# A change to a kernel

A Trainium2 kernel in raw Bass. Each change is traced through the code before it is run; then its result is given, and at the end why.

## The inputs

From the reference program:

~~~python
D_MODEL = 1024
BATCH = 1
SEQ = 256
DEPTH = 2
DEC_BATCH = 8
DEC_SEQ = 1
PAST_LEN = 2048
PAGE_SIZE = 128
D_CONV = D_MODEL // 2
CONV_W = 3
RET_HEADS = 4
RET_DK = 128
RET_DV = 128
D_RET = RET_HEADS * RET_DK
RET_CHUNK = 128
ROPE_BASE = 10000.0
D_FF = 3584
N_EXPERTS = 8
TOP_K = 2
D_EXPERT = 3584
D_PLE = 256
EPS = 1e-6
N_IN = 3 * D_CONV + 4 * D_RET + 2 * D_MODEL
N_DENSE = (DEPTH + 1) // 2
N_MOE = DEPTH // 2
kernel_name = "hybrid_conv_retention_moe_decoder_step"
_drawn_inputs = setup_inputs
def setup_inputs(seed: int = 0) -> dict:
    key = jax.random.key(seed)
    ks = jax.random.split(key, 32)
    f32 = jnp.float32
    nrm = lambda k, shape, scale: jax.random.normal(k, shape, f32) * scale
    gain = lambda k, shape: 1.0 + 0.02 * jax.random.normal(k, shape, f32)
    return {
        "x_prompt": nrm(ks[0], (BATCH, SEQ, D_MODEL), 1.0),
        "x_sample": nrm(ks[1], (DEC_BATCH, DEC_SEQ, D_MODEL), 1.0),
        "state_conv": nrm(ks[2], (DEPTH, DEC_BATCH, CONV_W - 1, D_CONV), 1.0),
        "state_ret": nrm(ks[3], (DEPTH, DEC_BATCH, RET_HEADS, RET_DK, RET_DV), 0.1),
        "p_prompt": nrm(ks[4], (DEPTH, BATCH, SEQ, D_PLE), 1.0),
        "p_sample": nrm(ks[5], (DEPTH, DEC_BATCH, DEC_SEQ, D_PLE), 1.0),
        "norm_mix_g": gain(ks[6], (DEPTH, D_MODEL)),
        "w_in": nrm(ks[7], (DEPTH, D_MODEL, N_IN), D_MODEL ** -0.5),
        "conv_w": nrm(ks[8], (DEPTH, CONV_W, D_CONV), CONV_W ** -0.5),
        "w_conv_out": nrm(ks[9], (DEPTH, D_CONV, D_MODEL), D_CONV ** -0.5),
        "w_ret_out": nrm(ks[10], (DEPTH, RET_HEADS * RET_DV, D_MODEL), (RET_HEADS * RET_DV) ** -0.5),
        "w_o": nrm(ks[11], (DEPTH, D_MODEL, D_MODEL), D_MODEL ** -0.5),
        "norm_ffn_g": gain(ks[12], (DEPTH, D_MODEL)),
        "w_dense_gu": nrm(ks[13], (N_DENSE, D_MODEL, 2 * D_FF), D_MODEL ** -0.5),
        "w_dense_down": nrm(ks[14], (N_DENSE, D_FF, D_MODEL), D_FF ** -0.5),
        "w_router": nrm(ks[15], (N_MOE, D_MODEL, N_EXPERTS), D_MODEL ** -0.5),
        "w_exp_gu": nrm(ks[16], (N_MOE, N_EXPERTS, D_MODEL, 2 * D_EXPERT), D_MODEL ** -0.5),
        "w_exp_down": nrm(ks[17], (N_MOE, N_EXPERTS, D_EXPERT, D_MODEL), D_EXPERT ** -0.5),
        "norm_ple_g": gain(ks[18], (DEPTH, D_MODEL)),
        "w_ple": nrm(ks[19], (DEPTH, D_PLE, D_MODEL), D_PLE ** -0.5),
        "w_ple_gate": nrm(ks[20], (DEPTH, D_MODEL, D_MODEL), D_MODEL ** -0.5),
        "norm_final_g": gain(ks[21], (D_MODEL,)),
    }
def setup_inputs(seed=0):
    import zlib
    import numpy as np
    out = dict(_drawn_inputs(seed))
    spreads = {}
    factors = {'norm_ple_g': 5.186, 'norm_final_g': 2.73}
    for name, (base, spread) in spreads.items():
        noise = np.random.default_rng([zlib.crc32(name.encode()), seed]).standard_normal(out[name].shape)
        drawn = base * np.exp(spread * noise) if base else spread * noise
        out[name] = __import__('jax').numpy.asarray(drawn.astype(out[name].dtype))
    for name, factor in factors.items():
        out[name] = (out[name] * factor).astype(out[name].dtype)
    return out
~~~

## The kernel

This version passes the check below. Parts that the changes do not touch are left out, as marked.

~~~python
import numpy as np
import concourse.bass as bass
from concourse import mybir
from contextlib import ExitStack
D = 1024
SEQ = 256
NB = 8
T = SEQ + NB
KT = D // 128
DC = 512
NH = 4
DK = 128
DR = NH * DK
# ... lines 14 to 20 left out
CH = 2048
RAW, CAST = 6, 3
AHEAD = 2
RING = 3
C_ID, C_ONE, C_CENT = 0, 128, 256
# ... lines 26 to 33 stand in the diff
def constants():
    c = np.zeros((128, NCONST), np.float32)
    c[:, C_ID:C_ID + 128] = np.eye(128)
    c[:, C_ONE:C_ONE + 128] = 1.0
    c[:, C_CENT:C_CENT + 128] = np.eye(128) - 1.0 / DK
    half = DK // 2
    inv = (10000.0 ** (-np.arange(half) / half)).astype(np.float32)
    pos = np.concatenate([np.arange(SEQ), np.full(NB, PAST)]).astype(np.float32)
    ang = (pos[None, :] * inv[:, None]).astype(np.float32).astype(np.float64)
    c[:half, C_COS:C_COS + T] = np.cos(ang)
    c[half:, C_COS:C_COS + T] = np.cos(ang)
    c[:half, C_SIN:C_SIN + T] = np.sin(ang)
    c[half:, C_SIN:C_SIN + T] = -np.sin(ang)
    m = np.arange(128)[:, None]
    l = np.arange(SEQ)[None, :]
    s = DK ** -0.5
    for h in range(NH):
        lg = float(np.log(np.float32(GAMMA[h])))
        d = np.where(l >= m, np.exp(np.maximum(l - m, 0) * lg), 0.0) * s
# ... lines 53 to 59 stand in the diff
    return c
def chunk_bases():
    b, at = [], 0
    for l in range(DEPTH):
        s = {}
# ... lines 65 to 91 left out
GAIN = {0: 0, 3: 8, 1: 16, 4: 24, 2: 32, 5: 40, 6: 48}
CONVW = 56
def program(nc, A, O):
# ... lines 95 to 98 left out
    with es:
        def sb(name, shape, dt=F32):
            return es.enter_context(nc.sbuf_tensor(name, shape, dt))
        def sem(name):
            return es.enter_context(nc.semaphore(name))
        raw = sb("raw", [128, RAW, CH])
        whi = sb("whi", [128, CAST, CH], F32R)
        wlo = sb("wlo", [128, CAST, CH], F32R)
        x = sb("x", [128, KT, T])
        xh = sb("xh", [128, KT * T], F32R)
        xl = sb("xl", [128, KT * T], F32R)
        z = sb("z", [128, 28 * T])
        con = sb("con", [128, NCONST])
        idr = sb("idr", [128, 128], F32R)
        vec = sb("vec", [128, 80])
        cst = sb("cst", [128, DEPTH, 4, 16])
        ph = sb("ph", [128, 4, T], F32R)
        pl = sb("pl", [128, 4, T], F32R)
        ub = sb("ub", [128, 4, 2 + SEQ])
        us = sb("us", [128, 4, NB])
        cbt = sb("cbt", [128, 4, 18])
        rstd = sb("rstd", [128, T])
        sq = sb("sq", [128, T])
        sacc = sb("sacc", [128, T])
        FR = 28 * T
        fr_at = nc.sbuf_usable_end - FR * 4
        fr_at -= fr_at % 32
        fr = nc.alloc_sbuf_tensor_at("fr", [128, FR], F32R, offset=fr_at)
        scr = nc.alloc_sbuf_tensor_at("scr", [128, 20 * T], F32, offset=fr_at + 8 * T * 4)
        PS = es.enter_context(nc.psum_tensor("PS", [128, 8, 512], F32))
        ident = con[:, C_ID:C_ID + 128]
        ones = con[:, C_ONE:C_ONE + 128]
        centre = con[:, C_CENT:C_CENT + 128]
        cos = con[:, C_COS:C_COS + T]
# ... lines 133 to 139 stand in the diff
        zt = z[:, :].rearrange("p (t c) -> p t c", c=T)
        frt = fr[:, :].rearrange("p (t c) -> p t c", c=T)
        xht = xh[:, :].rearrange("p (t c) -> p t c", c=T)
        xlt = xl[:, :].rearrange("p (t c) -> p t c", c=T)
        xtok = z[0:TT, 0:3 * D].rearrange("p (t f) -> p t f", t=3)
        ptok = scr[0:TT, 0:3 * 512].rearrange("p (t f) -> p t f", t=3)
        vrow = z[0:56, 4608:4736]
        wrow = z[0:24, 5760:5888]
        crow = z[0:16, 4736:4736 + 1024].rearrange("p (l f) -> p l f", l=DEPTH)
        CBt, CCt, CHt = zt[:, 0:4, :], zt[:, 4:8, :], zt[:, 8:12, :]
        Qt, Kt, Vt, Gt = zt[:, 12:16, :], zt[:, 16:20, :], zt[:, 20:24, :], zt[:, 24:28, :]
# ... lines 151 to 158 stand in the diff
        diag = scr[0:TT, 1056:2112].rearrange("p (n c) -> p n c", c=TT)
        gdiag = scr[:, 0:1024].rearrange("p (k c) -> p k c", k=KT)
        frs = sb("frs", [TT, 3, 3])
        FIN_BANK = ((3, 4), (5, 6), (7, 0))
        gstat = scr[0:TT, 5184:5208].rearrange("p (a n) -> p a n", a=2)
        htok_h = fr[0:TT, 0:3072].rearrange("p (t f) -> p t f", t=3)
        htok_l = fr[0:TT, 3072:6144].rearrange("p (t f) -> p t f", t=3)
        actT_h, actT_l = fr[:, 6144:6656], fr[:, 6656:7168]
        gx = z[:, 3072:3072 + D]
        gh, gl = xh[:, 0:D], xl[:, 0:D]
        yh, yl = xh[:, D:2 * D], xl[:, D:2 * D]
        sel = ph[0:TT, 0:2, :].rearrange("p a t -> p (a t)")[:, 0:384].rearrange("p (i s) -> p i s", i=3)
        selT = pl[:, 0, :]
# ... lines 172 to 179 stand in the diff
        srs = sb("srs", [128, 1])
        passes = sb("passes", [1, 2], I32)
        idx = sb("idx", [TT, 3, 8], U32)
        raw_landed = [sem(f"raw_landed{i}") for i in range(RAW)]
# ... lines 184 to 187 left out
        tile_ready, tile_taken = sem("tile_ready"), sem("tile_taken")
# ... lines 189 to 198 left out
        rope_ready, bank3_ready, vT_ready, ktok_ready, vtok_ready = (
            sem("rope_ready"), sem("bank3_ready"), sem("vT_ready"), sem("ktok_ready"), sem("vtok_ready"))
# ... lines 201 to 205 left out
        o_ready, o_taken, os_taken, cent_ready, oc_ready, osq_ready, og_ready = (
            sem("o_ready"), sem("o_taken"), sem("os_taken"), sem("cent_ready"), sem("oc_ready"),
            sem("osq_ready"), sem("og_ready"))
# ... lines 209 to 231 left out
                                                       sem("lgT_done"), sem("count_ready"))
        sq_root = sb("sq_root", [128, T])
        nwt = sb("nwt", [128, T])
        epsb = sb("epsb", [128, 1])
# ... lines 236 to 241 stand in the diff
            if norm in (3, 6):
                return x_ready, 8 * (norm // 3 - 1) + j + 1
            base = {0: 1, 1: TB[0]["o"], 2: TB[0]["down1"], 4: TB[1]["o"]}[norm]
            return tile_taken, base + j + 1
# ... lines 246 to 287 left out
        def _(sp):
# ... lines 289 to 294 left out
            sp.dma_start(con[:, 0:256], A["constants"][:, 0:256]).then_inc(in_id, 16)
# ... lines 296 to 298 left out
            sp.dma_start(xtok[0:SEQ - 2 * TT, 2, :], xp[2 * TT:SEQ, :]).then_inc(in_x, 16)
            sp.dma_start(xtok[SEQ - 2 * TT:TT, 2, :], xs).then_inc(in_x, 16)
            def rows(w, nk):
                return w.rearrange("(k p) n -> p k n", p=128)[:, 0:nk, :]
            for l in range(DEPTH):
                b = CB[l]
                win = rows(A["w_in"][l], 8)
                if l == 0:
                    for i in range(14):
                        load(b["in"] + i, win[:, :, 256 * i:256 * i + 256])
                        if i == 1:
                            sp.dma_start(con[:, 256:], A["constants"][:, 256:]).then_inc(in_con, 16)
# ... lines 311 to 357 left out
            for i in range(3):
                for hf, half in enumerate((out_left, out_right)):
# ... lines 360 to 363 left out
                    else:
                        sp.dma_start(O["y_prompt"][0, 2 * TT:SEQ, cols], xtok[0:80, 2, cols]).then_inc(out_sent, 16)
# ... lines 366 to 368 left out
        def _(pool):
# ... lines 370 to 374 left out
            def squares(norm):
                tiles = {0: 5, 5: 5, 6: 6}.get(norm, KT)
                for j in range(tiles):
# ... lines 378 to 382 left out
                    else:
                        link(pool.tensor_tensor(sq[:, :], x[:, j, :], x[:, j, :], ALU.mult))
                        ins = pool.tensor_tensor(sacc[:, :], sacc[:, :], sq[:, :], ALU.add)
# ... lines 386 to 394 left out
            pool.dma_start(ptok[0:80, 2, :].rearrange("p (l f) -> p l f", l=2), pp[2 * TT:SEQ]).then_inc(in_p, 16)
# ... lines 396 to 400 left out
            for l in range(DEPTH):
# ... lines 402 to 415 left out
                pool.wait_ge(tile_taken, t["in"] + 12)
# ... lines 417 to 419 left out
                pool.tensor_tensor(ub[:, :, 2:2 + SEQ], CCt[:, :, 0:SEQ], CHt[:, :, 0:SEQ], ALU.mult).then_inc(u_ready, 1)
                pool.tensor_tensor(us[:, :, :], CCt[:, :, SEQ:T], CHt[:, :, SEQ:T], ALU.mult).then_inc(u_ready, 1)
# ... lines 422 to 426 left out
                pool.tensor_copy(cbt[:, :, 0:2], ub[:, :, SEQ:SEQ + 2]).then_inc(pad_done, 1)
                pool.tensor_copy(new[:, :, :, 0], old[:, :, :, 1]).then_inc(pad_done, 1)
                pool.tensor_copy(new[:, :, :, 1], us[:, :, :]).then_inc(pad_done, 1)
                pool.wait_ge(pad_done, 1 + 3 * (l + 1))
# ... lines 431 to 436 stand in the diff
                for h in range(NH):
                    r = 4 * l + h
                    pool.wait_ge(s_new, 2 * r + 2)
                    pool.dma_start(O["ret_sample"][l, :, h, :, :].rearrange("b d e -> d b e"),
                                   St[r % 2].rearrange("p (b e) -> p b e", b=8)).then_inc(s_sent[r % 2], 16)
                    if h + 2 < NH:
# ... lines 443 to 450 left out
                for j in range(KT):
                    pool.wait_ge(tile_taken, t["ret"] + j + 1)
# ... lines 453 to 463 left out
        def dense_act(act, cast, root, split_x):
            b, t = CB[0], TB[0]
            def pair(q, c, tile, turns=0):
                gb = ffn_tiles(q)[0]
                cast(c + AHEAD, turns)
                act.wait_ge(tile_taken, tile + 2 + 12 * turns)
                nc.scalar.activation(gb, gb, ACT.Silu).then_inc(f_silu, 1)
                cast(c + 1 + AHEAD, turns)
            def hi(q, pos, turns=0):
                act.wait_ge(f_act, 1 + q + 3 * turns)
                dst = frt[:, ds(turns * 6 + 2 * pos, 2), :]
                nc.scalar.activation(dst, ffn_tiles(q)[2], ACT.Copy).then_inc(f_hi, 1)
            for hf in range(2):
                c0 = b["ffn"] + 22 * hf
                t0 = t[f"gu{hf}"]
                if hf == 0:
                    cast(c0 + AHEAD)
                    root(1)
                    act.wait_ge(tile_taken, t0 + 2)
# ... lines 483 to 486 left out
                with act.Fori(0, 2) as it:
                    for q in range(3):
                        pair(7 * hf + 1 + q, c0 + 2 + 2 * q, t0 + 4 + 4 * q, it)
                        hi(7 * hf + q, q, it)
                hi(7 * hf + 6, 6)
                for i in range(8):
                    cast(c0 + 14 + i + AHEAD)
                    if hf == 1 and i > 0:
                        split_x(2, (i - 1,))
            split_x(2, (7,))
        def ple_act(act, cast, root, split_x, l, turns=0):
# ... lines 498 to 500 left out
            def sigmoids(i):
                for j in (2 * i, 2 * i + 1):
                    act.wait_ge(tile_taken, t["pg"] + j + 1)
                    nc.scalar.activation(zt[:, 8 + j, :], zt[:, 8 + j, :], ACT.Sigmoid).then_inc(psig, 1)
            for i in range(4):
# ... lines 506 to 509 left out
                if last and i == 1:
                    for k in range(KT):
                        nc.scalar.activation(gdiag[:, k, :], ident, ACT.Copy,
                                             scale=vec[:, GAIN[6] + k:GAIN[6] + k + 1]).then_inc(gdiag_done, 1)
# ... lines 514 to 522 left out
        def moe_act(act, cast, root, split_x):
            b = CB[1]["ffn"]
            act.wait_ge(in_wr, 16)
            nc.scalar.activation(wrh[:, :], wrr[:, :], ACT.Copy).then_inc(wr_hi, 1)
            act.wait_ge(logit_ready, 1)
            nc.scalar.activation(rt[:, 0:3], PS[0:TT, 7, 24:27], ACT.Sqrt, bias=epsb[0:TT, :],
                                 scale=1.0 / D).then_inc(route_act, 1)
            def token(i):
                act.wait_ge(tok_ready, 2 * i + 1)
                nc.scalar.activation(htok_h[:, i // 2, 512 * (i % 2):512 * (i % 2) + 512],
                                     PS[0:TT, 3 + i % 2, :], ACT.Copy).then_inc(tokh_done, 1)
# ... lines 534 to 537 left out
            def gathered(it):
                act.wait_ge(gath_ready, it * 2 + 1)
                nc.scalar.activation(gx[:, 0:512], PS[:, 5, :], ACT.Copy).then_inc(gx_left, 1)
            def turned(it):
                for i in range(2):
                    act.wait_ge(gT_ready, it * 2 + i + 1)
                    nc.scalar.activation(gh[:, 512 * i:512 * i + 512], PS[:, 5 + i, :], ACT.Copy).then_inc(gh_done, 1)
            def gate(m):
                act.wait_ge(g_ready, m + 1)
                nc.scalar.activation(sgm, PS[:, 2, :], ACT.Silu, scale=srs[:, 0:1]).then_inc(sg_done, 1)
            def hi(m):
                act.wait_ge(aT_ready, m + 1)
                nc.scalar.activation(actT_h, PS[:, 4, :], ACT.Copy).then_inc(aTh_done, 1)
            def outputs(it):
                act.wait_ge(y_ready, it + 1)
                for i in range(2):
                    nc.scalar.activation(yh[:, 512 * i:512 * i + 512], PS[:, i, :], ACT.Copy,
                                         scale=sgate[:, 0:1]).then_inc(yh_done, 1)
# ... lines 556 to 608 left out
        def _(act):
            def cast(c, turns=0):
# ... lines 611 to 613 left out
                nc.scalar.activation(whi[:, c % CAST, :], raw[:, c % RAW, :], ACT.Copy).then_inc(hi_done, 1)
            def split_x(norm, tiles=range(KT)):
                for j in tiles:
                    act.wait_ge(*x_at(norm, j))
                    nc.scalar.activation(xht[:, j, :], x[:, j, :], ACT.Copy,
                                         scale=vec[:, GAIN[norm] + j:GAIN[norm] + j + 1]).then_inc(xh_ready, 1)
            def root(norm):
# ... lines 621 to 624 left out
                nc.scalar.activation(sq_root[:, :], PS[:, 3, 0:T], ACT.Sqrt, bias=epsb[:, :],
                                     scale=1.0 / D).then_inc(root_ready, 1)
# ... lines 627 to 633 left out
            nc.scalar.activation(idr[:, :], ident, ACT.Copy).then_inc(idr_done, 1)
            act.wait_ge(eps_done, 1)
            act.wait_ge(tile_taken, 1)
# ... lines 637 to 640 left out
            for l in range(DEPTH):
# ... lines 642 to 645 left out
                for i in range(1, 14):
                    cast(b["in"] + i + AHEAD)
                    if l == 0 and i == 2:
                        act.wait_ge(p_ready, 1)
                        nc.scalar.activation(ph[:, :, :], PS[:, 4:8, 0:T], ACT.Copy).then_inc(p_hi, 1)
                act.wait_ge(a32, l + 1)
                nc.scalar.activation(fr[:, 0:4 * T], CHt, ACT.Copy).then_inc(a_hi, 1)
# ... lines 653 to 656 left out
                nc.scalar.activation(cout, PS[0:18, 7, 0:512], ACT.Copy).then_inc(cout_ready, 1)
                def sigmoids(s):
                    for n in (2 * s - 4, 2 * s - 3):
                        act.wait_ge(tile_taken, t["gate"] + n + 1)
                        g = gate_tile(n)
                        nc.scalar.activation(g, g, ACT.Sigmoid).then_inc(gsig, 1)
                for s in range(SLOTS):
                    if s < NH:
                        h = s
                        act.wait_ge(bank3_ready, 6 * l + s + 1)
# ... lines 667 to 673 stand in the diff
                    if 1 <= s < NH + 1:
                        act.wait_ge(o_ready, 4 * l + s)
                        nc.scalar.activation(so[:, s - 1, :], PS[:, 5, 384:512], ACT.Copy).then_inc(so_ready, 1)
                        nc.scalar.activation(Qt[:, s - 1, 0:SEQ], PS[:, 5, 0:SEQ], ACT.Copy).then_inc(o_taken, 1)
                    if s == 6:
                        act.wait_ge(cent_ready, l + 1)
                        nc.scalar.activation(Qt, PS[:, 4:8, 0:T], ACT.Copy).then_inc(oc_ready, 1)
                    if s == 7:
                        act.wait_ge(var_ready, l + 1)
                        nc.scalar.activation(gstat[:, 0, :], PS[0:TT, 3, 0:12], ACT.Sqrt, bias=epsb[0:TT, :],
                                             scale=1.0 / DK).then_inc(groot_ready, 1)
# ... lines 685 to 689 left out
                    if s == 8:
                        act.wait_ge(r32, l + 1)
                        nc.scalar.activation(fr[:, 0:4 * T], Qt, ACT.Copy).then_inc(r_hi, 1)
# ... lines 693 to 697 left out
                def m_round(j):
                    act.wait_ge(m32, 8 * l + j + 1)
                    nc.scalar.activation(frt[:, 8 + j, :], zt[:, j, :], ACT.Copy).then_inc(m_hi, 1)
                def take_pw(j):
                    p = t["pw"] + j
                    act.wait_ge(tile_ready, p + 1)
                    nc.scalar.activation(zt[:, 20 + j, :], PS[:, p % RING, 0:T], ACT.Copy).then_inc(tile_taken, 1)
# ... lines 705 to 708 left out
                act.wait_ge(tile_taken, t["pw"])
# ... lines 710 to 726 left out
            nc.scalar.activation(frs[:, 0, :], PS[0:TT, 1, 0:3], ACT.Sqrt, bias=epsb[0:TT, :],
                                 scale=1.0 / D).then_inc(root_ready, 1)
            act.wait_ge(frs_ready, 1)
            for i in range(3):
                act.wait_ge(finT_ready, 1)
                nc.scalar.activation(xtok[:, i, 0:512], PS[0:TT, FIN_BANK[i][0], :], ACT.Copy,
                                     scale=frs[:, 1, i:i + 1]).then_inc(out_left, 1)
        def dense_dve(dve, v, cast, recip, take, split_x):
# ... lines 735 to 749 left out
            def product(q, p, turns=0):
                gb, ub_, ab = ffn_tiles(q)
                dve.wait_ge(f_silu, q + 1 + 3 * turns)
                dve.wait_ge(tile_taken, p + 4 + 12 * turns)
                v.tensor_tensor(ab, gb, ub_, ALU.mult).then_inc(f_act, 1)
            def rest(q, pos, turns=0):
# ... lines 756 to 758 left out
                v.tensor_tensor(frt[:, ds(turns * 6 + 14 + 2 * pos, 2), :], ab,
                                frt[:, ds(turns * 6 + 2 * pos, 2), :].bitcast(F32), ALU.subtract).then_inc(f_lo, 1)
            for hf in range(2):
# ... lines 762 to 768 left out
                for i in range(8):
# ... lines 770 to 774 left out
                    v.tensor_tensor(x[:, i, :], PS[:, p % RING, 0:T], x[:, i, :], ALU.add).then_inc(tile_taken, 1)
                    dve.wait_ge(tile_taken, p + 1)
# ... lines 777 to 801 left out
        def moe_dve(dve, v, cast, recip, take, split_x, link, n_chain, newton, more_squares):
            b = CB[1]["ffn"]
            dve.wait_ge(wr_hi, 1)
            v.tensor_tensor(wrl[:, :], wrr[:, :], wrh[:, :].bitcast(F32), ALU.subtract).then_inc(wr_lo, 1)
# ... lines 806 to 833 left out
            v.tensor_tensor(dif, top[:, :, 0:2], top[:, :, 0:1].to_broadcast([TT, 3, 2]),
                            ALU.subtract).then_inc(route_dve, 1)
# ... lines 836 to 876 left out
            v.tensor_scalar(passes[:, 1:2], cnt[:, 9:10], float(NE), -2.0, ALU.mult, ALU.add).then_inc(dve_chain, 1)
# ... lines 878 to 888 left out
            def turned(it):
                for i in range(2):
                    dve.wait_ge(gh_done, it * 2 + i + 1)
                    v.tensor_tensor(gl[:, 512 * i:512 * i + 512], PS[:, 5 + i, :],
                                    gh[:, 512 * i:512 * i + 512].bitcast(F32), ALU.subtract).then_inc(gl_done, 1)
            def outputs(it):
                for i in range(2):
                    dve.wait_ge(yh_done, it * 2 + i + 1)
                    v.scalar_tensor_tensor(yl[:, 512 * i:512 * i + 512], PS[:, i, :], sgate[:, 0:1],
                                           yh[:, 512 * i:512 * i + 512].bitcast(F32),
                                           ALU.mult, ALU.subtract).then_inc(yl_done, 1)
# ... lines 900 to 907 left out
            def lo(m):
                dve.wait_ge(aTh_done, m + 1)
                v.tensor_tensor(actT_l, PS[:, 4, :], actT_h.bitcast(F32), ALU.subtract).then_inc(aTl_done, 1)
# ... lines 911 to 988 left out
        def _(dve):
# ... lines 990 to 995 left out
            def cast(c, turns=0):
                dve.wait_ge(hi_done, RAW * turns + c + 1)
                v.tensor_tensor(wlo[:, c % CAST, :], raw[:, c % RAW, :],
                                whi[:, c % CAST, :].bitcast(F32), ALU.subtract).then_inc(lo_done, 1)
            def split_x(n8, norm, j):
                dve.wait_ge(xh_ready, n8 + j + 1)
                v.scalar_tensor_tensor(xlt[:, j, :], x[:, j, :], vec[:, GAIN[norm] + j:GAIN[norm] + j + 1],
                                       xht[:, j, :].bitcast(F32), ALU.mult, ALU.subtract).then_inc(xl_ready, 1)
# ... lines 1004 to 1027 left out
            def take(p, dst, in1, op=ALU.mult, turns12=0):
                dve.wait_ge(tile_ready, p + 1 + turns12)
                v.tensor_tensor(dst, PS[:, p % RING, 0:T], in1, op).then_inc(tile_taken, 1)
            v.memset(epsb[:, :], EPS).then_inc(eps_done, 1)
            dve.wait_ge(tile_ready, 1)
            v.tensor_copy(vec[:, 0:56], PS[:, 0, 0:56]).then_inc(tile_taken, 1)
            for j in range(KT):
                dve.wait_ge(tile_ready, 2 + j)
                v.tensor_copy(x[:, j, :], PS[:, (1 + j) % RING, 0:T]).then_inc(tile_taken, 1)
                dve.wait_ge(tile_taken, 2 + j)
# ... lines 1038 to 1044 left out
            v.tensor_copy(cst[:, :, :, :].rearrange("p l k c -> p (l k c)"), PS[:, 9 % RING, 0:128]).then_inc(tile_taken, 1)
            cast(1)
            dve.wait_ge(in_con, 16)
            for l in range(DEPTH):
                b, t = CB[l], TB[l]
                mixn = NORM_OF["in", l]
                def w_in(i):
# ... lines 1052 to 1056 left out
                    if l == 0 and i == 2:
                        dve.wait_ge(p_hi, 1)
                        v.tensor_tensor(pl[:, :, :], PS[:, 4:8, 0:T], ph[:, :, :].bitcast(F32), ALU.subtract).then_inc(p_lo, 1)
                def rope(X, half, n):
                    def tab(a, lo):
                        return a[lo:lo + 64, :].unsqueeze(1).to_broadcast([64, 4, T])
                    if half == 0:
                        v.tensor_tensor(rtmp[0:64], X[64:128], tab(sin, 64), ALU.mult).then_inc(dve_chain, 1)
                        n_chain[0] += 1
                        link(v.tensor_tensor(rtmp[64:128], X[0:64], tab(sin, 0), ALU.mult))
                    else:
                        link(v.tensor_tensor(X, X, cos.unsqueeze(1).to_broadcast([128, 4, T]), ALU.mult))
                        v.tensor_tensor(X, X, rtmp, ALU.add).then_inc(rope_ready, 1)
                        dve.wait_ge(rope_ready, n)
                old = cst[:, l, :, :].rearrange("p k (b w) -> p k b w", w=2)
                def conv(tap):
                    for j in range(4):
                        w = vec[:, CONVW + 12 * l + 4 * tap + j:CONVW + 12 * l + 4 * tap + j + 1]
                        yp, ys = CCt[:, j, 0:SEQ], CCt[:, j, SEQ:T]
                        if tap == 2:
                            v.tensor_scalar(yp, ub[:, j, 2:2 + SEQ], w, None, ALU.mult).then_inc(dve_chain, 1)
                            ins = v.tensor_scalar(ys, us[:, j, :], w, None, ALU.mult)
                        else:
                            v.scalar_tensor_tensor(yp, ub[:, j, tap:tap + SEQ], w, yp, ALU.mult, ALU.add).then_inc(dve_chain, 1)
# ... lines 1081 to 1084 left out
                for i in range(14):
# ... lines 1086 to 1094 left out
                    elif i in (11, 12):
                        rope(Kt, i - 11, 2 * l + 2)
                dve.wait_ge(a_hi, l + 1)
                v.tensor_tensor(fr[:, 4 * T:8 * T].rearrange("p (k t) -> p k t", k=4), CHt,
                                frt[:, 0:4, :].bitcast(F32), ALU.subtract).then_inc(a_lo, 1)
# ... lines 1100 to 1103 left out
                for s in range(SLOTS):
                    if 1 <= s < NH + 1:
                        r = 4 * l + s - 1
                        def state(hf):
                            dve.wait_ge(kv_outer, 2 * r + hf + 1)
                            S = St[r % 2][:, 512 * hf:512 * hf + 512]
                            v.scalar_tensor_tensor(S, S, float(np.float32(GAMMA[s - 1])), PS[:, 7, :],
                                                   ALU.mult, ALU.add).then_inc(s_new, 1)
                        dve.wait_ge(s_in[r % 2], 16 * (r // 2 + 1))
                        state(0)
# ... lines 1114 to 1121 stand in the diff
                    if 1 <= s < NH + 1:
                        state(1)
                    if s == 7:
                        dve.wait_ge(groot_ready, l + 1)
                        link(v.reciprocal(gstat[:, 1, :], gstat[:, 0, :]))
                        link(v.tensor_scalar(gstat[:, 0, :], PS[0:TT, 3, 0:12], 1.0 / DK, EPS, ALU.mult, ALU.add))
                        newton(gstat[:, 1, :], gstat[:, 0, :])
                        v.tensor_tensor(diag, ident[0:TT, 0:TT].unsqueeze(1).to_broadcast([TT, 12, TT]),
                                        gstat[:, 1, :].unsqueeze(2).to_broadcast([TT, 12, TT]), ALU.mult).then_inc(diag_ready, 1)
# ... lines 1131 to 1139 left out
                    if s == 9:
                        dve.wait_ge(r32, l + 1)
                        dve.wait_ge(r_hi, l + 1)
                        v.tensor_tensor(fr[:, 4 * T:8 * T].rearrange("p (k t) -> p k t", k=4), Qt,
                                        frt[:, 0:4, :].bitcast(F32), ALU.subtract).then_inc(r_lo, 1)
                    if s < 2:
                        for j in range(4 * s, 4 * s + 4):
                            p = t["conv"] + j
                            dve.wait_ge(tile_ready, p + 1)
                            v.tensor_copy(zt[:, j, :], PS[:, p % RING, 0:T]).then_inc(tile_taken, 1)
# ... lines 1150 to 1152 left out
                def m_rest(j):
                    dve.wait_ge(m_hi, 8 * l + j + 1)
                    v.tensor_tensor(frt[:, 16 + j, :], zt[:, j, :], frt[:, 8 + j, :].bitcast(F32),
                                    ALU.subtract).then_inc(m_lo, 1)
                dve.wait_ge(a_gated, 8 * (l + 1))
                for i in range(2):
                    for j in range(4 * i, 4 * i + 4):
# ... lines 1160 to 1165 left out
                        v.tensor_tensor(rg_, PS[:, p % RING, 0:T], rg_, ALU.mult).then_inc(tile_taken, 1)
# ... lines 1167 to 1171 left out
                dve.wait_ge(tile_taken, t["o"])
                fn = NORM_OF["ffn", l]
                for i in range(4):
# ... lines 1175 to 1177 left out
                    for j in (2 * i, 2 * i + 1):
                        p = t["o"] + j
                        dve.wait_ge(tile_ready, p + 1)
                        v.tensor_tensor(x[:, j, :], PS[:, p % RING, 0:T], x[:, j, :], ALU.add).then_inc(tile_taken, 1)
                        dve.wait_ge(tile_taken, p + 1)
# ... lines 1183 to 1213 left out
        def moe_pe(pe, ready, three, chunk, stat):
            mm = nc.tensor.matmul
# ... lines 1216 to 1230 left out
            def places():
# ... lines 1232 to 1238 left out
                pe.wait_ge(tile_taken, TB[1]["o"] + 8)
# ... lines 1240 to 1302 left out
            def scatter(it, tiles, banks=(5, 6)):
                for j in tiles:
# ... lines 1305 to 1308 left out
                    mm(out, yl[:, 128 * j:128 * j + 128], selT, start=False, stop=True).then_inc(scat_ready, 1)
# ... lines 1310 to 1386 left out
        def _(pe):
            mm = nc.tensor.matmul
            def ready(c, turns=0):
                pe.wait_ge(lo_done, RAW * turns + c + 1)
            def free(p, turns12=0):
                if p >= RING:
                    pe.wait_ge(tile_taken, p - RING + 1 + turns12)
                return PS[:, p % RING, 0:T]
            def three(out, wh, wl, ah, al, first, last, begins=False):
# ... lines 1396 to 1399 left out
                return mm(out, wl, ah, start=False, stop=last)
# ... lines 1401 to 1414 left out
            def stat(norm):
# ... lines 1416 to 1419 left out
                if shared:
                    pe.wait_ge(sq2_ready, 1 + norm // 5)
                    mm(PS[:, 3, 0:T], ones, nwt[:, :], start=True, stop=False)
                mm(PS[:, 3, 0:T], ones, sacc[:, :], start=not shared, stop=True).then_inc(stat_ready, 1)
            pe.wait_ge(in_id, 16)
            pe.wait_ge(in_vec, 64)
            nc.tensor.transpose(PS[:, 0, 0:56], vrow, con[0:56, C_ID:C_ID + 56]).then_inc(tile_ready, 1)
            pe.wait_ge(in_x, 48)
            for j in range(KT):
                out = free(1 + j)
                for i in range(3):
                    ins = nc.tensor.transpose(out[:, TT * i:TT * i + TT], xtok[:, i, 128 * j:128 * j + 128],
                                              con[0:TT, C_ID:C_ID + TT])
# ... lines 1433 to 1435 left out
            nc.tensor.transpose(PS[:, 9 % RING, 128:152], wrow, con[0:24, C_ID:C_ID + 24])
            for l in range(DEPTH):
                for k in range(4):
                    ins = nc.tensor.transpose(PS[:, 9 % RING, (4 * l + k) * 16:(4 * l + k) * 16 + 16],
                                              crow[:, l, 128 * k:128 * k + 128], con[0:16, C_ID:C_ID + 16])
            ins.then_inc(tile_ready, 1)
            for l in range(DEPTH):
# ... lines 1443 to 1448 left out
                if l == 0:
                    pe.wait_ge(in_p, 64)
                    for j in range(4):
                        for i in range(3):
                            ins = nc.tensor.transpose(PS[:, 4 + j, TT * i:TT * i + TT], ptok[:, i, 128 * j:128 * j + 128],
                                                      con[0:TT, C_ID:C_ID + TT])
# ... lines 1455 to 1458 left out
                pe.wait_ge(ms_ready, turn_of(NORM_OF["in", l]) + 1)
                pe.wait_ge(cbt_ready, l + 1)
                pe.wait_ge(p_lo, 1)
                for k in range(4):
# ... lines 1463 to 1473 stand in the diff
                        if r > 0:
# ... lines 1475 to 1481 stand in the diff
                            mm(PS[:, 5, 384:512], ktok[:, 128 * i:128 * i + 128], vtok[:, 128 * i:128 * i + 128],
                               start=i == 0, stop=i == 1)
                        pe.wait_ge(sc_ready, 2 * r + 2)
                        mm(PS[:, 5, 0:256], vtok[:, 0:128], sc[:, 0:256], start=True, stop=False, skip_group_check=True)
                        mm(PS[:, 5, 128:256], vtok[:, 128:256], sc[:, 256:384], start=False, stop=True,
                           skip_group_check=True).then_inc(o_ready, 1)
                        pe.wait_ge(s_new, 2 * r + 1)
                        outer(1)
                    if s < NH + 2:
                        if s > 2:
                            pe.wait_ge(os_taken, 4 * l + s - 2)
# ... lines 1493 to 1499 stand in the diff
                            for i in range(NB):
                                ins = mm(PS[:, 3, 384 + i:385 + i], St[r % 2][:, 128 * i:128 * i + 128],
                                         Qt[:, s - 2, SEQ + i:SEQ + i + 1], start=True, stop=True)
                        ins.then_inc(bank3_ready, 1)
# ... lines 1504 to 1510 stand in the diff
                        pe.wait_ge(os_taken, 4 * l + 4)
                        pe.wait_ge(o_taken, 4 * l + 4)
                        for h in range(NH):
                            ins = mm(PS[:, 4 + h, 0:T], centre, Qt[:, h, :], start=True, stop=True)
                        ins.then_inc(cent_ready, 1)
                    if s == 7:
                        pe.wait_ge(osq_ready, l + 1)
                        for h in range(NH):
                            for i in range(3):
                                ins = mm(PS[0:TT, 3, 3 * h + i:3 * h + i + 1], rtmp[:, h, TT * i:TT * i + TT],
                                         ones[:, 0:1], start=True, stop=True)
                        ins.then_inc(var_ready, 1)
                    if s == 8:
                        pe.wait_ge(diag_ready, l + 1)
                        for h in range(NH):
                            ins = mm(PS[:, 4 + h, 0:T], ones[0:TT, :], diag[:, 3 * h:3 * h + 3, :], start=True, stop=True)
# ... lines 1527 to 1540 left out
                if l == 0:
                    for hf in range(2):
                        c0, t0 = b["ffn"] + 22 * hf, t[f"gu{hf}"]
                        if hf == 0:
# ... lines 1545 to 1551 left out
                        for i in range(8):
                            chunk(c0 + 14 + i, t[f"down{hf}"] + i, 14, 1, frt[:, 0:14, :], frt[:, 14:28, :],
                                  each=(f_lo, [7 * hf + k // 2 + 1 for k in range(14)]) if i == 0 else None)
# ... lines 1555 to 1559 left out
            pe.wait_ge(tile_taken, TB[1]["pg"] + 8)
            for k in range(KT):
                if k == 6:
                    pe.wait_ge(sq_ready, 7)
                    pe.wait_ge(sq2_ready, 4)
                    for i in range(3):
                        for n, part in enumerate((sacc, nwt, sq_root)):
                            ins = mm(PS[0:TT, 1, i:i + 1], part[:, TT * i:TT * i + TT], ones[:, 0:1],
# ... lines 1568 to 1570 left out
                for i in range(3):
                    ins = mm(PS[0:TT, FIN_BANK[i][k // 4], 128 * (k % 4):128 * (k % 4) + 128],
# ... lines 1573 to 1595 left out
~~~

## The check

Each version is built for the chip and then run in the instruction-level simulator with its race detector on. The run must end, and the outputs must be finite and agree with the reference within bounds. A version can fail by a data race, a semaphore race, a deadlock, NaN or inf, wrong values, a read of memory that it has not written, or a refusal by the build. The simulator fills memory that was never written with NaN and refuses most reads of bytes that still belong to an earlier tile.

## Change 1, to the kernel above

~~~diff
--- before.py
+++ after.py
@@ -26,8 +26,9 @@
 C_COS, C_SIN = 384, 384 + T
 C_DEC = C_SIN + T
 C_KD = C_DEC + NH * SEQ
-C_EYE8 = C_KD + NH * 2
-C_IOTA = C_EYE8 + 8
+C_EYE24 = C_KD + NH * 2
+C_M1, C_M2 = C_EYE24 + 8, C_EYE24 + 9
+C_IOTA = C_EYE24 + 10
 C_TRI = C_IOTA + 128
 NCONST = C_TRI + TT
 GAMMA = [1.0 - 2.0 ** (-5.0 - h) for h in range(NH)]
@@ -53,7 +54,9 @@
         c[:, C_DEC + h * SEQ:C_DEC + (h + 1) * SEQ] = d
         for i in range(2):
             c[:, C_KD + 2 * h + i] = np.exp((SEQ - 1 - 128 * i - m[:, 0]) * lg) * s
-    c[:8, C_EYE8:C_EYE8 + 8] = np.eye(8)
+    c[:24, C_EYE24:C_EYE24 + 8] = np.tile(np.eye(8), (3, 1))
+    c[8:16, C_M1] = 1.0
+    c[16:24, C_M2] = s
     c[:, C_IOTA:C_IOTA + 128] = np.arange(128)[None, :]
     t = np.arange(TT)
     c[:TT, C_TRI:C_TRI + TT] = (t[:, None] < t[None, :])
@@ -133,7 +136,8 @@
         sin = con[:, C_SIN:C_SIN + T]
         dec = con[:, C_DEC:C_DEC + NH * SEQ].rearrange("p (h l) -> p h l", h=NH)
         kd = con[:, C_KD:C_KD + 8]
-        eye8 = con[0:8, C_EYE8:C_EYE8 + 8]
+        eye24 = con[0:24, C_EYE24:C_EYE24 + 8]
+        m1, m2 = con[0:24, C_M1:C_M1 + 1], con[0:24, C_M2:C_M2 + 1]
         iota = con[0:TT, C_IOTA:C_IOTA + 128]
         iota8 = con[0:TT, C_IOTA:C_IOTA + 8]
         tri = con[0:TT, C_TRI:C_TRI + TT]
@@ -151,8 +155,9 @@
         rtmp = scr[:, 0:4 * T].rearrange("p (h t) -> p h t", h=4)
         ktok, vtok = scr[:, 0:256], scr[:, 256:512]
         sc = scr[:, 512:896]
-        vd = scr[0:8, 896:1920].rearrange("p (b e) -> p b e", b=8)
-        kss = scr[0:8, 1920:2048]
+        vd = fr[0:24, 8 * T + 896:8 * T + 1920].rearrange("p (b e) -> p b e", b=8)
+        kraw = scr[0:24, 896:1024]
+        kst = fr[0:24, 8 * T + 1920:8 * T + 2048]
         St = [scr[:, 2112 + 1024 * i:3136 + 1024 * i] for i in range(2)]
         so = scr[:, 4160:4672].rearrange("p (h e) -> p h e", h=4)
         cout = scr[0:18, 4672:5184]
@@ -172,8 +177,9 @@
         sgm, aam = z[:, 0:512], z[:, 512:1024]
         wrr = sb("wrr", [128, 64])
         rt = z[0:TT, 1600:2200]
-        wrh = sb("wrh", [128, 64], F32R)
-        wrl = sb("wrl", [128, 64], F32R)
+        wr2 = sb("wr2", [128, 128], F32R)
+        wrh, wrl = wr2[:, 0:64], wr2[:, 64:128]
+        vst = wr2[0:24, :]
         lgT = z[0:NE, 2400:2400 + T]
         posm = sb("posm", [TT, 3, ITEMS + 1])
         rg = sb("rg", [TT, 3, 2 + ITEMS])
@@ -236,6 +242,7 @@
         sgate = sb("sgate", [128, 1])
         eps_done, pprod = sem("eps_done"), sem("pprod")
         ms_ready = sem("ms_ready")
+        kst_ready, vst_ready, kv_rows, kraw_ready = sem("kst_ready"), sem("vst_ready"), sem("kv_rows"), sem("kraw_ready")
         def x_at(norm, j):
             if norm == 5:
                 return moe_done, 1
@@ -431,6 +438,11 @@
                 pool.nop().then_inc(cbt_ready, 1)
                 pool.wait_ge(y_conv, l + 1)
                 pool.tensor_tensor(CHt, CBt, CCt, ALU.mult).then_inc(a32, 1)
+                pool.wait_ge(rope_ready, 2 * l + 2)
+                pool.wait_ge(tile_taken, t["in"] + 24)
+                for n, X in enumerate((Kt, Vt)):
+                    pool.tensor_copy(sq[:, 96 * n:96 * n + 96].rearrange("p (h c b) -> p h c b", h=NH, c=3),
+                                     X[:, :, SEQ:T].unsqueeze(2).to_broadcast([128, NH, 3, NB])).then_inc(kv_rows, 1)
                 pool.wait_ge(cout_ready, l + 1)
                 pool.dma_start(O["conv_prompt"][l, 0, :, :], cout[0:2, :]).then_inc(cout_sent, 16)
                 pool.dma_start(O["conv_sample"][l].rearrange("b w c -> (b w) c"), cout[2:18, :]).then_inc(cout_sent, 16)
@@ -667,7 +679,8 @@
                         for i in range(2):
                             nc.scalar.activation(ktok[:, 128 * i:128 * i + 128], PS[:, 3, 128 * i:128 * i + 128], ACT.Copy,
                                                  scale=kd[:, 2 * h + i:2 * h + i + 1]).then_inc(ktok_ready, 1)
-                        nc.scalar.activation(kss, PS[0:8, 3, 256:384], ACT.Copy, scale=float(DK ** -0.5)).then_inc(ktok_ready, 1)
+                        nc.scalar.activation(kst, PS[0:24, 3, 256:384], ACT.Copy, scale=m1).then_inc(ktok_ready, 1)
+                        nc.scalar.activation(kraw, PS[0:24, 3, 256:384], ACT.Copy).then_inc(kraw_ready, 1)
                     if 2 <= s < NH + 2:
                         act.wait_ge(bank3_ready, 6 * l + s + 1)
                         nc.scalar.activation(Qt[:, s - 2, SEQ:T], PS[:, 3, 384:384 + NB], ACT.Copy).then_inc(os_taken, 1)
@@ -1114,8 +1127,17 @@
                     if s < NH:
                         dve.wait_ge(vT_ready, 4 * l + s + 1)
                         v.tensor_copy(vtok, PS[:, 6, 0:256]).then_inc(vtok_ready, 1)
-                        v.tensor_tensor(vd, PS[0:8, 6, 256:384].unsqueeze(1).to_broadcast([8, 8, 128]),
-                                        eye8.unsqueeze(2).to_broadcast([8, 8, 128]), ALU.mult).then_inc(vtok_ready, 1)
+                        v.tensor_scalar(vst, PS[0:24, 6, 256:384], m2, None, ALU.mult).then_inc(vst_ready, 1)
+                        dve.wait_ge(ktok_ready, 12 * l + 3 * s + 3)
+                        dve.wait_ge(kraw_ready, 4 * l + s + 1)
+                        v.tensor_tensor(kst, kraw, kst.bitcast(F32), ALU.subtract).then_inc(kst_ready, 1)
+                        dve.wait_ge(vst_ready, 8 * l + 2 * s + 1)
+                        v.scalar_tensor_tensor(vst, PS[0:24, 6, 256:384], float(DK ** -0.5), vst.bitcast(F32),
+                                               ALU.mult, ALU.subtract).then_inc(vst_ready, 1)
+                        dve.wait_ge(vst_ready, 8 * l + 2 * s + 2)
+                        dve.wait_ge(kst_ready, 4 * l + s + 1)
+                        v.tensor_tensor(vd, vst.bitcast(F32).unsqueeze(1).to_broadcast([24, 8, 128]),
+                                        eye24.unsqueeze(2).to_broadcast([24, 8, 128]), ALU.mult).then_inc(vtok_ready, 1)
                         dve.wait_ge(score_ready, 4 * l + s + 1)
                         v.tensor_tensor(sc[:, 0:256], PS[:, 4, 0:256], dec[:, s, :], ALU.mult).then_inc(sc_ready, 1)
                         v.tensor_tensor(sc[:, 256:384], PS[:, 4, 256:384], dec[:, s, 0:128], ALU.mult).then_inc(sc_ready, 1)
@@ -1463,11 +1485,13 @@
                     ins = nc.tensor.transpose(PS[0:18, 7, 128 * k:128 * k + 128], cbt[:, k, :], ident)
                 ins.then_inc(cbT_ready, 1)
                 pe.wait_ge(rope_ready, 2 * l + 2)
+                pe.wait_ge(kv_rows, 2 * l + 2)
                 pe.wait_ge(tile_taken, t["in"] + 24)
                 for s in range(SLOTS):
                     if s > 0 and s <= NH:
                         h, r = s - 1, 4 * l + s - 1
                         pe.wait_ge(ktok_ready, 3 * r + 3)
+                        pe.wait_ge(kst_ready, r + 1)
                         pe.wait_ge(vtok_ready, 2 * r + 2)
                         if h == 0:
                             pe.wait_ge(cout_ready, l + 1)
@@ -1475,7 +1499,7 @@
                             pe.wait_ge(s_new, 2 * r)
                             pe.wait_ge(o_taken, r)
                         def outer(hf):
-                            mm(PS[:, 7, :].rearrange("p (b e) -> p b e", b=4), kss, vd[:, 4 * hf:4 * hf + 4, :],
+                            mm(PS[:, 7, :].rearrange("p (b e) -> p b e", b=4), kst, vd[:, 4 * hf:4 * hf + 4, :],
                                start=True, stop=True).then_inc(kv_outer, 1)
                         outer(0)
                         for i in range(2):
@@ -1493,7 +1517,7 @@
                         if s < NH:
                             for i in range(2):
                                 nc.tensor.transpose(PS[:, 3, 128 * i:128 * i + 128], Kt[:, s, 128 * i:128 * i + 128], ident)
-                            ins = nc.tensor.transpose(PS[0:8, 3, 256:384], Kt[:, s, SEQ:T], ident)
+                            ins = nc.tensor.transpose(PS[0:24, 3, 256:384], sq[:, 24 * s:24 * s + 24], ident)
                         if s >= 2:
                             r = 4 * l + s - 2
                             pe.wait_ge(s_new, 2 * r + 2)
@@ -1504,7 +1528,7 @@
                     if s < NH:
                         for i in range(2):
                             nc.tensor.transpose(PS[:, 6, 128 * i:128 * i + 128], Vt[:, s, 128 * i:128 * i + 128], ident)
-                        nc.tensor.transpose(PS[0:8, 6, 256:384], Vt[:, s, SEQ:T], ident).then_inc(vT_ready, 1)
+                        nc.tensor.transpose(PS[0:24, 6, 256:384], sq[:, 96 + 24 * s:120 + 24 * s], ident).then_inc(vT_ready, 1)
                         mm(PS[:, 4, 0:256], Kt[:, s, 0:128], Qt[:, s, 0:256], start=True, stop=True)
                         mm(PS[:, 4, 256:384], Kt[:, s, 128:256], Qt[:, s, 128:256], start=True, stop=True).then_inc(score_ready, 1)
                     if s == 6:
~~~

### Trace

1. Hunks in order.
 - Offsets: `C_EYE24`, `C_M1`, `C_M2`; IOTA and TRI move by 2 columns.
 - Constants: three stacked 8x8 eyes, ones in rows 8-15 of M1, `s` in rows 16-23 of M2.
 - Views `eye24`, `m1`, `m2`.
 - `vd`, `kst` become 24-row F32R views in `fr`; `kraw` is F32 in `scr`.
 - `wrh`/`wrl` become halves of `wr2`; `vst` aliases it.
 - Four new semaphores.
 - Pool copies sample columns of K and V into `sq`, `kv_rows` +2 per layer.
 - ACT writes `kst` and `kraw` from bank 3.
 - DVE builds `vst`, `kst`, `vd` from bank 6.
 - PE waits `kv_rows` and `kst_ready`, takes `kst` as stationary, and transposes 24 columns of `sq` into banks 3 and 6.

2. Offsets. T=264, C_SIN=648, C_DEC=912, C_KD=1936, C_EYE24=1944, M1=1952, M2=1953, IOTA=1954, TRI=2082, NCONST=2170. No columns overlap. `s = DK ** -0.5` is set before the head loop and still holds that value at `c[16:24, C_M2] = s`.

3. Space. Printed tensors: raw 49152, whi+wlo 49152, x/xh/xl 25344, z 29568, con 8680, idr 512, vec 320, cst 512, ph+pl 8448, ub 4128, us 128, cbt 288, rstd/sq/sacc 3168, fr 29568. These make 208968. frs, wrr, wr2, passes and idx add 908 (209876); sq_root and nwt add 2112, giving 211988, plus a few small columns. About 208 KiB is usable. About 1000 bytes remain for `posm`, `rg` and unseen tensors, and ITEMS is not printed. Growth is 8 bytes in con (8672 to 8680, at most 32 with padding); wr2's 512 equals the old pair. The total cannot be closed, but the growth is tiny.

4. Arithmetic, head s. Rows 0-7, 8-15 and 16-23 of bank 3 all hold k. ACT makes `kst` = 0, k_hi, 0. DVE `kraw - kst` gives round(k)=k_hi, k_lo, k_hi. `vst` starts as 0, 0, (sv)_hi; the second operation gives (sv)_hi, (sv)_hi, (sv)_lo. The K=24 contraction sums k_hi·v_hi + k_lo·v_hi + k_hi·v_lo, with scale `s` present once, on v where it was formerly on k. `eye24` selects batch b in each group, and its 0/1 product keeps rounded values rounded. The values agree with the old product up to the lo·lo term.

5. Layout of `sq`. Output [128,4,3,8] fills 96 columns in order h, c, b; the input is Kt [128,4,8] with a stride-0 third axis. Head 0 uses 0:24, head 1 24:48, head 3 72:96; V uses 96:120 to 168:192. That matches `sq[:, 24*s:24*s+24]` and `sq[:, 96+24*s:120+24*s]`. Each transpose takes [128,24] to 24 rows with the full `ident`. All columns are written, so no NaN enters.

6. Does Pool read finished K and V? `rope_ready` reaches 2l+2 only after the K rope, whose increment is on the final add. `tile_taken` at in+24 covers tiles 20-23, which is Vt. PE waits `kv_rows` 2l+2: values 2 and 4, two increments from one engine, threshold the full sum.

7. Does the copy overwrite `sq` while squares are in use? The last square's add feeds `sacc`, then stat in bank 3, the root and the projection takes. The wait on in+24 lies behind those as far as the printed code shows. The next squares need x after the o projection, behind PE's transposes of `sq`. Part of `squares` is left out; printed uses of `sq` are on Pool only.

8. Can the Pool waits deadlock? Pool has already raised `a32` before them. The DVE ropes precede its `a_hi` wait, and the in tiles need nothing later from Pool. PE issues the `cbT` transposes before `kv_rows`, so `cout_ready` is reachable. No cycle appears.

9. DVE now waits on ACT in step s: `ktok_ready` 12l+3s+3. For l=0, s=0 that is 3; s=3 gives 12; l=1, s=0 gives 15. ACT needs `bank3_ready` 6l+s+1. PE reaches it in step s after `s_new` 2r+1 for head s-1, incremented by `state(0)`, which DVE runs earlier in step s. `outer(0)` needs `kst_ready` and `vtok_ready` of head s-1, both from DVE step s-1. The `s_new` 2r+2 wait for head s-2 comes from `state(1)` in DVE step s-1. The chain goes forward only. Casts in ACT's left-out lines cannot be checked.

10. `kraw` is scr[896:1024] and `vd` covers scr columns 896:1920: the same bytes. Could `vd` overwrite `kraw` before it is read? DVE waits `kst_ready` 4l+s+1 before writing `vd`, and that operation was the reader. Could ACT's next `kraw` overwrite `vd` while PE reads it? In step s+1 PE issues `outer(0)`, `outer(1)`, then the bank 3 writes, the last of them carrying `bank3_ready`; ACT waits for it. The Trainium skill's TensorE page states that matmuls complete in program order, so both reads are over.

11. `kst` over time: ACT write, `ktok_ready`, DVE subtraction, `kst_ready`, PE outer. ACT's next write is behind `bank3_ready`. The in-place subtraction is elementwise at identical addresses.

12. `vst` has same-engine dependencies. The DVE page of the Trainium skill says the drain does not make a same-engine read-after-write safe. The waits are `vst_ready` 8l+2s+1, then 8l+2s+2: 1,2 at s=0; 7,8 at s=3; 9,10 at layer 1. Each increment is on the producer. The next head's first write follows `vT_ready`, before which PE waited on `vtok_ready` 2r+2, the completion of the `vd` operation that read `vst`.

13. PSUM. Does PE overwrite bank 3 while ACT reads it for `kraw`? PE has no wait on `kraw_ready`, but `kst_ready` r+1 follows DVE's wait on `kraw_ready`. In the head steps bank 6 is read by DVE alone, and its last read there precedes the second `vst_ready`, hence `vtok_ready`. At most one tensor input of each DVE operation is PSUM. Bank 3 `384:392` stays clear of 256:384.

14. Operand rules: outer has F32R on both sides, [24,128] by [24,4,128], N=512, one bank. Both are written through F32R views by ACT or DVE. The two-SBUF-input operations all start at partition 0. `m1` and `m2` are [24,1] F32 columns, loaded under `in_con`, as for `kd`.

15. Alias `wr2`. `wrh` and `wrl` are written in the layer 1 MoE, `wrh` behind `in_wr` only. If that code runs after the mixer in ACT's order, ACT has passed `os_taken`-side work of head 3, which follows PE's wait on `vtok_ready`. `wr_hi` precedes `wrl` on DVE, which is past its own mixer. The call sites are left out; the functions hold MoE work and nothing printed hoists them. `diag` and `rtmp` reuse comes at steps 6-7, behind all outers.

16. Weighing: no printed line yields a fault. The riskiest access is `kraw` sharing bytes with `vd`, closed by `dve.wait_ge(kst_ready, 4 * l + s + 1)` on one side and `bank3_ready` on the other. Remaining doubt lies in the left-out uses of `sq`, `wrh` and `eye8`, and in the space. The forecast is a pass.

Verdict before the run: it passes the check (chance of passing: 86 in 100).

### Result

The version passed the check. It also gave the right result on a Trainium2 chip.

## Why change 1 passed

A near version failed with a data race:

~~~text
PsumBankConflict: PSUM bank conflict (core 0): DVE READ(PS) and the earlier Activation READ(PS) both use PSUM bank 3, partitions 0-31, and nothing orders them: the earlier instruction is Activation instruction #49 and engine DVE is only synchronized with Activation instructions through #48.
Prior Instruction I-1414 : ACT Activation wait:S[bank3_ready]>=3 out=[dt.float32@z_set+3424:[[7392, 128], [1, 8]]] in=[dt.float32@PS_set+1920:[[4096, 128], [1, 8]], 0, 1, 0] func=ActivationFunctionType.Copy  update:S[os_taken]++1
[cut]
~~~

From that version to this one:

~~~diff
--- before.py
+++ after.py
@@ -157,4 +157,5 @@
         sc = scr[:, 512:896]
         vd = fr[0:24, 8 * T + 896:8 * T + 1920].rearrange("p (b e) -> p b e", b=8)
+        kraw = scr[0:24, 896:1024]
         kst = fr[0:24, 8 * T + 1920:8 * T + 2048]
         St = [scr[:, 2112 + 1024 * i:3136 + 1024 * i] for i in range(2)]
@@ -242,5 +243,5 @@
         eps_done, pprod = sem("eps_done"), sem("pprod")
         ms_ready = sem("ms_ready")
-        kst_ready, vst_ready, kv_rows = sem("kst_ready"), sem("vst_ready"), sem("kv_rows")
+        kst_ready, vst_ready, kv_rows, kraw_ready = sem("kst_ready"), sem("vst_ready"), sem("kv_rows"), sem("kraw_ready")
         def x_at(norm, j):
             if norm == 5:
@@ -680,4 +681,5 @@
                                                  scale=kd[:, 2 * h + i:2 * h + i + 1]).then_inc(ktok_ready, 1)
                         nc.scalar.activation(kst, PS[0:24, 3, 256:384], ACT.Copy, scale=m1).then_inc(ktok_ready, 1)
+                        nc.scalar.activation(kraw, PS[0:24, 3, 256:384], ACT.Copy).then_inc(kraw_ready, 1)
                     if 2 <= s < NH + 2:
                         act.wait_ge(bank3_ready, 6 * l + s + 1)
@@ -1128,9 +1130,11 @@
                         v.tensor_scalar(vst, PS[0:24, 6, 256:384], m2, None, ALU.mult).then_inc(vst_ready, 1)
                         dve.wait_ge(ktok_ready, 12 * l + 3 * s + 3)
-                        v.tensor_tensor(kst, PS[0:24, 3, 256:384], kst.bitcast(F32), ALU.subtract).then_inc(kst_ready, 1)
+                        dve.wait_ge(kraw_ready, 4 * l + s + 1)
+                        v.tensor_tensor(kst, kraw, kst.bitcast(F32), ALU.subtract).then_inc(kst_ready, 1)
                         dve.wait_ge(vst_ready, 8 * l + 2 * s + 1)
                         v.scalar_tensor_tensor(vst, PS[0:24, 6, 256:384], float(DK ** -0.5), vst.bitcast(F32),
                                                ALU.mult, ALU.subtract).then_inc(vst_ready, 1)
                         dve.wait_ge(vst_ready, 8 * l + 2 * s + 2)
+                        dve.wait_ge(kst_ready, 4 * l + s + 1)
                         v.tensor_tensor(vd, vst.bitcast(F32).unsqueeze(1).to_broadcast([24, 8, 128]),
                                         eye24.unsqueeze(2).to_broadcast([24, 8, 128]), ALU.mult).then_inc(vtok_ready, 1)
~~~

The riskiest place is bank 3. In a head step ACT reads its columns 0:384, then, for `2 <= s < NH + 2`, columns 384:392 under `os_taken`. The subtraction that makes `kst` therefore must not read this bank on DVE without an order against both of these reads.

The near version did: `v.tensor_tensor(kst, PS[0:24, 3, 256:384], kst.bitcast(F32), ALU.subtract)`, after only the `ktok_ready` wait. The message names ACT's read waiting for `bank3_ready>=3` with input at PS+1920 (3·512+384) and output at z+3424 (12·264+256). That is l=0, s=2, writing `Qt[:, 0, SEQ:T]`. `ktok_ready` orders DVE with the `kst` activation, likely #48, and not with #49. The DVE partner is likely the head 2 subtraction; the message does not print it.

The rule is in the message and on the PSUM page: two engines on one bank and quadrant need an order, even for two reads at different columns.

Here ACT copies the rows to SBUF, and DVE reads `v.tensor_tensor(kst, kraw, kst.bitcast(F32), ALU.subtract)` after `dve.wait_ge(kraw_ready, 4 * l + s + 1)`. `kraw` shares bytes with `vd`, so the added `dve.wait_ge(kst_ready, 4 * l + s + 1)` keeps `vd` behind that read. The near version's effect on a chip: not run.

The trace in hindsight. The forecast was right. Steps 10 to 13 decided it, closing the `kraw`/`vd` bytes, `vst` and PE's rewriting of banks 3 and 6. Two phrases are false, without effect on the verdict. Step 1 says that DVE builds `kst` from bank 6, but it builds it from `kraw`, which ACT copies from bank 3, as step 4 has it. Step 7 says that the printed uses of `sq` are on Pool only, but PE's new transposes read it too. The gap is in 13: it asked about PE against ACT in bank 3, and called bank 6 "read by DVE alone", but did not ask whether DVE and ACT could read bank 3 together. That is the near version's fault. Step 16 thus named the byte sharing as the riskiest access, a real risk but not the one this failure showed. Steps 3, 7, 9 and 15 left doubts on unprinted lines: space, other uses of `sq`, ACT's casts and the MoE call sites. The pass settles these for the simulator, and the chip's right result agrees.

To carry over. When a split into rounded part and rest makes a second engine read a PSUM bank, look for the first engine's next access to that bank and quadrant, reads at other columns included. If the rows are staged in SBUF instead, check what else uses those bytes.
